# A change to a kernel

A Trainium2 kernel in raw Bass. Each change is traced through the code before it is run; then its result is given, and at the end why.

## The inputs

From the reference program:

~~~python
D_MODEL = 1024
BATCH = 1
SEQ = 256
DEPTH = 1
HQ_A = 8
HKV_A = 2
DH_A = 64
WINDOW = 128
BLOCK_A = 128
H_B = 4
DK_B = 128
DV_B = 256
GK_RANK = 16
GATE_NORMALIZER = 16.0
CHUNK_B = 64
SUB_B = 16
D_FF = 2816
CONV_W = 3
EPS = 1e-6
QA_W = HQ_A * DH_A
KVA_W = HKV_A * DH_A
QKB_W = H_B * DK_B
VB_W = H_B * DV_B
SPLITS = (QA_W, KVA_W, KVA_W, QKB_W, QKB_W, VB_W, VB_W, GK_RANK, D_MODEL, D_MODEL)
IN_W = QA_W + 2 * KVA_W + 2 * QKB_W + 2 * VB_W + GK_RANK + 2 * D_MODEL
DEPTH_2 = 2
N_EVEN = (DEPTH_2 + 1) // 2
N_ODD = DEPTH_2 // 2
POOL_WINDOWS = (2, 4, 8, 16)
POOL_GROUPS = len(POOL_WINDOWS)
POOL_GROUP_DIM = D_MODEL // POOL_GROUPS
SSM_EXPAND = 2
SSM_D_INNER = SSM_EXPAND * D_MODEL
SSM_HEAD_DIM = 64
SSM_N_HEADS = SSM_D_INNER // SSM_HEAD_DIM
SSM_N_GROUPS = 8
SSM_HEADS_PER_GROUP = SSM_N_HEADS // SSM_N_GROUPS
SSM_D_STATE = 128
SSM_CONV = 4
SSM_CHUNK = 128
SSM_BC_DIM = SSM_N_GROUPS * SSM_D_STATE
SSM_CONV_DIM = SSM_D_INNER + 2 * SSM_BC_DIM
N_EXPERTS = 8
def setup_inputs(seed=0):
    out = dict(first_inputs(seed))
    for name, value in second_inputs(seed + 1).items():
        if name != "x":
            out[name + "_2"] = value
    return out
def setup_inputs(seed=0):
    import zlib
    import numpy as np
    out = dict(_drawn_inputs(seed))
    spreads = {}
    factors = {'q_norm_g': 2.897, 'k_norm_g': 3.176, 'sinks': 9.761, 'conv_b': 2.866}
    for name, (base, spread) in spreads.items():
        noise = np.random.default_rng([zlib.crc32(name.encode()), seed]).standard_normal(out[name].shape)
        drawn = base * np.exp(spread * noise) if base else spread * noise
        out[name] = jnp.asarray(drawn.astype(out[name].dtype))
    for name, factor in factors.items():
        out[name] = (out[name] * factor).astype(out[name].dtype)
    return out
~~~

## The kernel

This version passes the check below. Parts that the changes do not touch are left out, as marked.

~~~python
import concourse.bass as bass
from concourse import mybir
from contextlib import ExitStack
F32 = mybir.dt.float32
F32R = mybir.dt.float32r
BF16 = mybir.dt.bfloat16
I32 = mybir.dt.int32
ALU = mybir.AluOpType
ACT = mybir.ActivationFunctionType
AX = mybir.AxisListType
P = 128
S = 256
T = S // P
D = 1024
DC = D // P
# ... lines 16 to 24 left out
C_GA = C_GK + GKR
# ... lines 26 to 30 left out
DI, BC, NH, NG, HPG, HD = 2048, 1024, 32, 8, 4, 64
XBC = DI + 2 * BC
XBCC = XBC // P
# ... lines 34 to 36 left out
UC = 2048
RAW, SPL = 6, 3
WB = 512
def schedule():
    first, at = {}, 0
# ... lines 42 to 46 left out
UNIT = schedule()
# ... lines 48 to 59 left out
def bcast(ap, axis, n):
    a = ap.unsqueeze(axis)
    shape = list(a.shape)
    shape[axis] = n
    return a.to_broadcast(shape)
def block_kernel(nc, I, out, stop="all"):
    ctx = ExitStack()
    with ctx:
# ... lines 68 to 88 left out
        w_hi = sb("w_hi", [P, SPL, UC], F32R)
        w_lo = sb("w_lo", [P, SPL, UC], F32R)
        a0_hl = sb("a0", [P, DC, 2, S], F32R)
        a0_hi, a0_lo = a0_hl[:, :, 0], a0_hl[:, :, 1]
        A1_AT = 212480
# ... lines 94 to 102 left out
        stat = sb("stat", [P, 64])
        sm = sb("sm", [P, 9, T * NH])
# ... lines 105 to 115 left out
        ident, upper, lower, ones = (cst[:, k * P:(k + 1) * P] for k in range(4))
# ... lines 117 to 140 left out
        ps = [ctx.enter_context(nc.psum_tensor(f"ps{b}", [P, 512], F32)) for b in range(8)]
        raw_full = [sem(f"raw_full{k}") for k in range(RAW)]
        hi_done, lo_done, unit_used = sem("hi_done"), sem("lo_done"), sem("unit_used")
# ... lines 144 to 156 left out
            def link(self, ins):
                self.n += 1
                ins.then_inc(self.sem, 1)
                self.eng.wait_ge(self.sem, self.base * self.per + self.n)
# ... lines 161 to 177 left out
        def split_hi(act, u, rounds=0):
            if u >= LAST:
                return
            act.wait_ge(raw_full[u % RAW], 16 * rounds + 16 * (u // RAW + 1))
            if u >= SPL:
                act.wait_ge(unit_used, RAW * rounds + u - SPL + 1)
            for part in (slice(0, UC // 2), slice(UC // 2, UC)):
                nc.scalar.activation(w_hi[:, u % SPL, part], raw[:, u % RAW, part], ACT.Copy).then_inc(hi_done, 1)
        def split_lo(dve, u, rounds=0, halves=(0, 1)):
            if u >= LAST:
                return
            for n in halves:
                part = slice(n * (UC // 2), (n + 1) * (UC // 2))
                dve.wait_ge(hi_done, 2 * RAW * rounds + 2 * u + n + 1)
                last = nc.vector.tensor_tensor(w_lo[:, u % SPL, part], raw[:, u % RAW, part],
                                               w_hi[:, u % SPL, part].bitcast(F32), ALU.subtract)
            if 1 in halves:
                last.then_inc(lo_done, 1)
        def mm3(o, lh, ll, rh, rl, start, stop):
            nc.tensor.matmul(o, lh, rh, start=start, stop=False, skip_group_check=True)
            nc.tensor.matmul(o, lh, rl, start=False, stop=False, skip_group_check=True)
            return nc.tensor.matmul(o, ll, rh, start=False, stop=stop, skip_group_check=True)
        def mm_rows(pe, u, banks, rounds=0, n=WB, halves=(0, 1), turn=None, middle=None):
            for half in halves:
                if u + half == 0:
                    pe.wait_ge(lo_first, 1)
                else:
                    pe.wait_ge(lo_done, RAW * rounds + u + half + 1)
                slot = (u + half) % SPL
                for k in range(4):
                    kc = 4 * half + k
                    if u + half == 0 and k == 2:
                        pe.wait_ge(lo_done, 1)
                    if turn:
                        pe.wait_ge(turn_lo, 2 * TURN[turn] + kc + 1)
                    for t in range(T):
                        cols = slice(k * n, (k + 1) * n)
                        last = mm3(banks[t][:, 0:n], a0_hi[:, kc, t * P:(t + 1) * P], a0_lo[:, kc, t * P:(t + 1) * P],
                                   w_hi[:, slot, cols], w_lo[:, slot, cols], kc == 0, kc == DC - 1)
                    if middle and k == 1:
                        middle()
                last.then_inc(unit_used, 1)
        def mm_cols(pe, u, outs, rounds=0, n=WB, turn=None, middle=None):
            for half in range(2):
                if half and middle:
                    middle()
                pe.wait_ge(lo_done, RAW * rounds + u + half + 1)
                slot = (u + half) % SPL
                for k in range(4):
# ... lines 227 to 229 left out
                    for f in range(n // P):
                        cols = slice(k * n + f * P, k * n + (f + 1) * P)
                        last = mm3(outs[f], w_hi[:, slot, cols], w_lo[:, slot, cols], a0_hi[:, kc, :], a0_lo[:, kc, :],
                                   kc == 0 and f % 2 == 0, kc == DC - 1)
                last.then_inc(unit_used, 1)
        def mm_down(pe, u, src_hi, src_lo, banks, first, last_one, rounds=0, tiles=T, nk=2, second_tile=None):
            pe.wait_ge(lo_done, RAW * rounds + u + 1)
            slot = u % SPL
            for k in range(nk):
                for t in range(tiles):
# ... lines 240 to 242 left out
                    for half in range(2):
                        cols = slice(k * D + half * 512, k * D + (half + 1) * 512)
                        mm = mm3(banks[2 * t + half][:, :], lh, ll, w_hi[:, slot, cols], w_lo[:, slot, cols],
                                 first and k == 0, last_one and k == nk - 1)
            mm.then_inc(unit_used, 1)
        def mm_down_last(pe, u, src_hi, src_lo, banks, nk=2):
            pe.wait_ge(lo_done, u + 1)
            slot = u % SPL
            for t in range(T):
                for k in range(nk):
                    lh, ll = src_hi[:, k, t * P:(t + 1) * P], src_lo[:, k, t * P:(t + 1) * P]
                    for half in range(2):
                        cols = slice(k * D + half * 512, k * D + (half + 1) * 512)
                        mm = mm3(banks[2 * t + half][:, :], lh, ll, w_hi[:, slot, cols], w_lo[:, slot, cols],
                                 False, k == nk - 1)
                mm.then_inc(unit_used if t else tile_done, 1)
# ... lines 259 to 308 left out
        def turn_act(act, name, dst_hi, chunks, bank=0):
# ... lines 310 to 321 left out
        def turn_dve(dve, name, dst_hi, dst_lo, chunks, bank=0):
            for b in range(chunks // 2):
                dve.wait_ge(turn_hi, 2 * (TURN[name] + b + 1))
                nc.vector.tensor_tensor(dst_lo(2 * b, 2), ps[bank + b][:, :].rearrange("p (c s) -> p c s", c=2),
                                        dst_hi(2 * b, 2).bitcast(F32), ALU.subtract).then_inc(turn_lo, 2)
        def turn_gain_dve(dve, name, dst_hi, dst_lo, chunks, gain, first=0):
            for c in range(first, chunks):
                dve.wait_ge(turn_hi, 2 * TURN[name] + c + 1)
                g = gain(c)
                nc.vector.scalar_tensor_tensor(dst_lo(c, 1), turn_at(name, c), vec[:, g:g + 1], dst_hi(c, 1).bitcast(F32),
                                               ALU.mult, ALU.subtract).then_inc(turn_lo, 1)
# ... lines 333 to 366 left out
        def halves(v, lv):
            m = 64 >> lv
            pairs = v.rearrange("p h (b r) -> p (h b) r", r=2 * m)
            return pairs[:, :, 0:m], pairs[:, :, m:2 * m], pairs[:, :, m - 1:m].to_broadcast([P, HB * P // (2 * m), m])
# ... lines 371 to 378 left out
        cv = region(0, XBCC, S)
        zs = region(0, T, DI)
        xs = region(8192, T, DI)
        s_b0 = region(12288, NG, P)
        s_ex = (region(13312, HPG, P), region(13824, HPG, P), gla[:, 0, 0])
        s_cb = region(14336, P)
# ... lines 385 to 390 stand in the diff
            return cv[:, 4 * b:4 * b + 4, :]
        def cv_dyn(i, b):
            return arena[:, bass.ds(i * (12 * S) + 4 * b * S, 4 * S)].rearrange("p (c s) -> p c s", c=4)
        def xt_dst(r):
            if r < 8:
                return xs[:, r // 4, (r % 4) * 512:(r % 4 + 1) * 512]
            return s_b0[:, 4 * (r - 8):4 * (r - 8) + 4, :].rearrange("p g n -> p (g n)")
        Z_BANKS = (4, 6, 4, 6)
        SCAT = (0, 1, 6, 7)
        m_xT = region(0, DC, S)
        m_p, m_pt = region(2048, T, P), region(2304, T, P)
        y_row = region(1024, D)
        y_back = [[region(TMP + t * D, D) for t in range(T)], [region(9216 + t * D, D) for t in range(T)]]
        m_sg, m_act, m_y = region(4096, 512), region(4608, 512), region(5120, D)
        m_row = m_y
        m_rt = region(6144, 24, T * NE)
        m_tok, m_gate = m_rt[:, 19, 0:T], m_rt[:, 21, 0:1]
        m_one = a0_hi[:, 0:T, P:S]
# ... lines 409 to 427 left out
        sd_y, sd_l, sd_dta, sd_acs, sd_te, sd_ex = (sem("sd_" + k) for k in ("y", "l", "dta", "acs", "te", "ex"))
        c_vec, c_tap, c_one, c_two, c_conv, c_silu = (sem("c_" + k) for k in ("vec", "tap", "one", "two", "conv", "silu"))
        xt_ps, xt_act, xt_dve, zs_done = sem("xt_ps"), sem("xt_act"), sem("xt_dve"), sem("zs_done")
        st_skip, st_xd, st_seg, st_ex, st_cb, st_w, st_y, st_s, st_sc, st_acc = (
            sem("st_" + k) for k in ("skip", "xd", "seg", "ex", "cb", "w", "y", "s", "sc", "acc"))
        sy_gated, sy_done = sem("sy_gated"), sem("sy_done")
        r_T, r_h, r_hd, r_w, r_sel, r_first, r_lg, r_m, r_e, r_rank, r_tab, r_pos = (
            sem("r_" + k) for k in ("T", "h", "hd", "w", "sel", "first", "lg", "m", "e", "rank", "tab", "pos"))
# ... lines 436 to 442 left out
        def _(pool):
            n = [0]
            def link(ins):
                n[0] += 1
                ins.then_inc(s_const, 1)
                pool.wait_ge(s_const, n[0])
# ... lines 449 to 476 left out
            for n in range(T * LEVELS):
# ... lines 478 to 482 left out
                nc.gpsimd.tensor_tensor(to_right, right, middle, ALU.subtract).then_inc(gl_d, 1)
            pool.wait_ge(at_o, 4)
            nc.gpsimd.tensor_tensor(g_kd, g_b[:, 0, :, P - 1:P].to_broadcast([P, HB, P]), g_b[:, 0],
                                    ALU.subtract).then_inc(gl_i, 1)
            if level >= PHASES.index("pool"):
                pool.wait_ge(x_new, UPD["mix"])
                K = Chain(pool, "band_chain")
                for g in range(4):
# ... lines 491 to 505 left out
                    nc.gpsimd.tensor_tensor(first, first, ident, ALU.subtract).then_inc(pl_ready, 1)
                pool.dma_start(p_scale, I["pool_scale_2"].to_broadcast([P, D])).then_inc(pool_in, 16)
            if level >= 4:
                pool.dma_start(token_rows[S:S + P, :].rearrange("p (a n) -> p a n", n=64),
                               bcast(pad[:, 0:64], 1, D // 64)).then_inc(rows_out, 16)
# ... lines 511 to 519 left out
                pool.dma_start(result_rows.rearrange("(i p) d -> i p d", p=P),
                               bcast(token_rows[S:S + P, :], 0, MAX_TASKS)).then_inc(y_out, 16)
                pool.wait_ge(sd_dta, 1)
# ... lines 523 to 526 left out
                for k in range(2 * NG):
                    g, t = k // 2, k % 2
                    heads = slice(t * NH + HPG * g, t * NH + HPG * (g + 1))
                    xv = xs[:, t, g * 256:(g + 1) * 256].rearrange("p (r e) -> p r e", r=HPG)
                    if k >= 2:
                        pool.wait_ge(st_y, k - 1)
                    nc.gpsimd.tensor_tensor(s_xd[k % 2], xv, bcast(dt[:, heads], 2, HD), ALU.mult).then_inc(st_xd, 1)
                    pool.wait_ge(st_xd, 3 * g + (1 if t == 0 else 3))
                    if t == 0:
                        if g:
                            pool.wait_ge(st_s, g)
                        nc.gpsimd.tensor_tensor(s_xe, s_xd[0], bcast(tend[:, heads], 2, HD), ALU.mult).then_inc(st_xd, 1)
                    nc.gpsimd.tensor_tensor(xv, xv, bcast(d_skip[:, HPG * g:HPG * (g + 1)], 2, HD),
                                            ALU.mult).then_inc(st_skip, 1)
            if level >= PHASES.index("all"):
                pool.wait_ge(sq_sum, 12)
                pool.dma_start(moe_g, I["moe_norm_w_2"].to_broadcast([P, D])).then_inc(s_moe_g, 16)
                pool.wait_ge(x_new, UPD["ssd"])
                pool.dma_start(fin_w, I["final_norm_w_2"].unsqueeze(0).to_broadcast([P, D])).then_inc(pool_in, 16)
# ... lines 546 to 577 left out
        def _(sp):
# ... lines 579 to 619 left out
            def ffn(f):
# ... lines 621 to 624 left out
                with sp.Fori(0, STEPS // 2) as i:
                    for p in range(2):
                        u = u0 + 2 + 3 * p
                        cols = bass.ds(i * 512 + 256 * (1 + p), 256)
# ... lines 629 to 694 left out
        def _(act):
# ... lines 696 to 779 left out
            for w in range(24):
# ... lines 781 to 827 left out
                if w % 2:
                    i = w // 2
                    cols = block_cols(i)
                    act.wait_ge(unit_used, used(u0 + w))
# ... lines 832 to 848 left out
            def ffn(f):
# ... lines 850 to 866 left out
                def part(dst, bank, u, rounds, done):
                    act.wait_ge(unit_used, used(u, rounds))
# ... lines 869 to 933 left out
            if level >= 4:
                D0, X0, Z0, O0 = UNIT["dt"], UNIT["xbc"], UNIT["z"], UNIT["sout"]
# ... lines 936 to 945 left out
                def conv_block(b, rounds, blk, chunk):
                    split_hi(act, X0 + 2 * b + 3, rounds)
                    act.wait_ge(unit_used, used(X0 + 2 * b + 1, rounds))
# ... lines 949 to 970 left out
                def z_out(b):
                    act.wait_ge(unit_used, used(Z0 + 2 * b + 1))
                    for t in range(T):
                        last = nc.scalar.activation(zs[:, t, b * WB:(b + 1) * WB], ps[Z_BANKS[b] + t][:, :], ACT.Silu)
                    last.then_inc(zs_done, 1)
                def decays(k):
# ... lines 977 to 980 left out
                    for r in range(HPG):
                        hd = t * NH + HPG * g + r
                        last = nc.scalar.activation(s_ex[k % 3][:, r, :], ps[k % 2][:, r * P:(r + 1) * P], ACT.Relu,
                                                    scale=-1.0, bias=acs[:, hd:hd + 1])
                    C.link(last)
                    nc.scalar.activation(s_ex[k % 3], s_ex[k % 3], ACT.Exp, scale=-1.0).then_inc(st_ex, 1)
                for b in range(3):
                    split_hi(act, Z0 + 2 * b + 3)
                    split_hi(act, Z0 + 2 * b + 4)
# ... lines 990 to 1004 stand in the diff
                split_hi(act, O0 + 4)
                turn_gain_act(act, "y", chunks_two(a0_hi, a1_hi), 2 * DC, lambda c: V_GN + c, DC)
                split_hi(act, O0 + 5)
                sqrt_table(act)
                for t in range(T):
                    C.link(nc.scalar.activation(ssd_junk, xs[:, t, :], ACT.Square, accum_out=ss[:, t:t + 1]))
                nc.scalar.activation(sd, ss, ACT.Sqrt, scale=1.0 / DI, bias=SSM_EPS).then_inc(sq_sum, T)
                for u in range(6, 10):
                    split_hi(act, O0 + u)
            if level >= 5:
# ... lines 1015 to 1037 left out
                def gate_up_hi(n):
                    split_hi(act, M0, n)
                    split_hi(act, M0 + 1, n)
                    act.wait_ge(unit_used, RAW * n + M0)
# ... lines 1042 to 1044 left out
                def task_hi(i, more):
# ... lines 1046 to 1063 left out
                    for k in range(2):
                        if k == 0:
                            act.wait_ge(m_half, i + 1)
                        else:
                            act.wait_ge(unit_used, RAW * n + (M0 + 6))
# ... lines 1069 to 1074 left out
                def first_silu(n, first=False):
# ... lines 1076 to 1078 left out
                    act.wait_ge(unit_used, used(M0 + 1, n))
# ... lines 1080 to 1096 left out
        def _(dve):
# ... lines 1098 to 1101 left out
            nc.vector.tensor_tensor(w_lo[:, 0, 0:UC // 2], raw[:, 0, 0:UC // 2], w_hi[:, 0, 0:UC // 2].bitcast(F32),
                                    ALU.subtract).then_inc(lo_first, 1)
            turn_gain_dve(dve, "mix", chunks_of(a0_hi), chunks_of(a0_lo), 4, lambda c: V_MIX + c, 2)
            dve.wait_ge(hi_done, 2)
            nc.vector.tensor_tensor(w_lo[:, 0, UC // 2:UC], raw[:, 0, UC // 2:UC], w_hi[:, 0, UC // 2:UC].bitcast(F32),
                                    ALU.subtract).then_inc(lo_done, 1)
# ... lines 1108 to 1125 left out
            def at_maximum(step):
# ... lines 1127 to 1138 left out
                nc.vector.tensor_tensor(at_sink[step], sinks[:, 4 * j:4 * j + 4], at_neg[step],
                                        ALU.add).then_inc(at_m, 1)
            def at_divide(t):
# ... lines 1142 to 1145 left out
                nc.vector.tensor_tensor(ya[:, t, :].rearrange("p (h d) -> p h d", d=DH),
                                        ps[AT_OUT][:, :].rearrange("p (h d) -> p h d", d=DH),
                                        bcast(rs, 2, DH), ALU.mult).then_inc(at_y, 1)
            def at_squares():
# ... lines 1150 to 1153 left out
                nc.vector.tensor_reduce(stat[:, 8:28].rearrange("p (t h) -> p t h", t=T),
                                        at_sq.rearrange("p t (h d) -> p t h d", d=DH), AX.X, ALU.add).then_inc(at_ss, 1)
# ... lines 1156 to 1172 left out
            def gl_diag(t):
                dve.wait_ge(gl_a, t + 1)
                nc.vector.tensor_tensor(g_acc[:, t], ps[7][:, :].rearrange("p (h i) -> p h i", h=HB),
                                        bcast(ident, 1, HB), ALU.mult).then_inc(gl_m, 1)
# ... lines 1177 to 1199 left out
            for w in range(24):
# ... lines 1201 to 1244 left out
                if w % 2:
                    i = w // 2
                    cols = block_cols(i)
                    dve.wait_ge(unit_used, used(u0 + w))
# ... lines 1249 to 1258 left out
            dve.wait_ge(unit_used, used(u0 + 1))
            for t in range(T):
                for half in range(2):
                    cols = slice(C_GA + half * 512, C_GA + (half + 1) * 512)
# ... lines 1263 to 1269 left out
            for t in range(T):
                if t == 0:
                    dve.wait_ge(tile_done, 1)
                else:
                    dve.wait_ge(unit_used, used(UNIT["wb"] + 3))
                for half in range(2):
# ... lines 1276 to 1278 left out
                    nc.vector.tensor_tensor(merged[:, t, at], merged[:, t, at], gb, ALU.add).then_inc(br_m, 1)
# ... lines 1280 to 1282 left out
            def update(u_last, n, factor=False):
                for t in range(T):
                    if t == 0:
                        dve.wait_ge(tile_done, n)
                    else:
                        dve.wait_ge(unit_used, used(u_last))
                    for half in range(2):
                        at = slice(half * 512, (half + 1) * 512)
                        if factor:
                            nc.vector.scalar_tensor_tensor(x[:, t, at], ps[4 + 2 * t + half][:, :], rstd[:, t:t + 1],
                                                           x[:, t, at], ALU.mult, ALU.add).then_inc(x_new, 1)
                        else:
                            nc.vector.tensor_tensor(x[:, t, at], x[:, t, at], ps[4 + 2 * t + half][:, :],
                                                    ALU.add).then_inc(x_new, 1)
            update(UNIT["wo"] + 3, 2)
            def ffn(f):
                u0 = UNIT[f"ffn{f}"]
                for c in range(DC):
                    dve.wait_ge(turn_hi, 2 * TURN[f"ffn{f}"] + 2 * (c // 2) + 2)
                    g = (V_FFN if f == 0 else V_DENSE) + c
                    nc.vector.scalar_tensor_tensor(a0_lo[:, c, :], raw_turn(c), vec[:, g:g + 1], a0_hi[:, c, :].bitcast(F32),
                                                   ALU.mult, ALU.subtract).then_inc(turn_lo, 1)
# ... lines 1305 to 1316 left out
                def gate(j, u, rounds):
# ... lines 1318 to 1324 left out
                    nc.vector.tensor_tensor(f_g, f_g, bcast(f_rstd, 1, 2), ALU.mult).then_inc(f_gate, 1)
# ... lines 1326 to 1345 left out
                def product_lo(j, at):
                    dve.wait_ge(f_hi, STEPS * f + j + 1)
                    nc.vector.tensor_tensor(a1_lo[:, at:at + 2, :], f_p, a1_hi[:, at:at + 2, :].bitcast(F32),
                                            ALU.subtract).then_inc(f_lo, 1)
# ... lines 1350 to 1389 left out
            if level >= 2:
                norm_dve(dve, "pool", C)
                turn_gain_dve(dve, "pooled", chunks_of(a1_hi), chunks_of(a1_lo), DC, lambda c: V_POOL + c)
                for half in range(2):
                    if half:
                        split_lo(dve, UNIT["ffn1"] + 1, 0, (0,))
                    for t in range(T):
# ... lines 1397 to 1400 left out
                        else:
                            dve.wait_ge(unit_used, used(UNIT["pool"]))
                        at = slice(half * 512, (half + 1) * 512)
                        nc.vector.tensor_tensor(x[:, t, at], x[:, t, at], ps[4 + 2 * t + half][:, :],
                                                ALU.add).then_inc(x_new, 1)
            if level >= 3:
                ffn(1)
            if level >= 4:
                D0, X0, Z0, O0 = UNIT["dt"], UNIT["xbc"], UNIT["z"], UNIT["sout"]
                norm_dve(dve, "ssd", C)
                turn_gain_dve(dve, "ssd", chunks_of(a0_hi), chunks_of(a0_lo), DC, lambda c: V_SSD + c)
                dve.wait_ge(unit_used, used(D0))
                nc.vector.tensor_copy(dt_raw[0:NH, :], ps[6][0:NH, 0:S]).then_inc(sd_raw, 1)
                split_lo(dve, X0 + 1)
                split_lo(dve, X0 + 2)
                dve.wait_ge(sd_T, 1)
                nc.vector.tensor_tensor(lgt.rearrange("p (t h) -> p t h", t=T),
                                        ps[6][:, S:S + T * NH].rearrange("p (t h) -> p t h", t=T),
# ... lines 1419 to 1427 stand in the diff
                    nc.vector.tensor_copy(taps[:, 4, 0:4], vec[:, bass.ds(blk * 4 + V_SCB, 4)]).then_inc(c_vec, 1)
                def conv_block(b, rounds, blk):
                    split_lo(dve, X0 + 2 * b + 3, rounds)
                    dve.wait_ge(c_vec, blk + 1)
                    for tap, done in ((2, c_one), (1, c_two), (0, c_conv)):
                        sh = SCONV - 1 - tap
                        for fc in range(4):
# ... lines 1435 to 1438 left out
                            last = nc.vector.scalar_tensor_tensor(
                                o, ps[2 * (b % 3) + fc // 2][:, col:col + S - sh], taps[:, tap, fc:fc + 1], o,
                                ALU.mult, ALU.add)
                        last.then_inc(done, 1)
                        if tap:
                            dve.wait_ge(done, blk + 1)
                    split_lo(dve, X0 + 2 * b + 4, rounds)
                    if b < 7:
# ... lines 1447 to 1456 stand in the diff
                    conv_block(b, 0, b)
                for r in range(1, 10, 2):
                    dve.wait_ge(xt_ps, r + 1)
                    nc.vector.tensor_copy(xt_dst(r), ps[r % 4][:, :]).then_inc(xt_dve, 1)
                for u in range(3, 9):
                    split_lo(dve, Z0 + u)
                dve.wait_ge(sd_ex, 1)
                def accumulate(k):
                    g, t = k // 2, k % 2
                    heads = slice(t * NH + HPG * g, t * NH + HPG * (g + 1))
# ... lines 1467 to 1473 stand in the diff
                                                   ALU.add)
                    if t:
                        C.link(last)
                        last = nc.vector.tensor_tensor(xv, xv, before, ALU.add)
                    last.then_inc(st_acc, 1)
                    dve.wait_ge(st_acc, k + 1)
                    zv = zs[:, t, g * 256:(g + 1) * 256].rearrange("p (r e) -> p r e", r=HPG)
                    nc.vector.tensor_tensor(xv, xv, zv, ALU.mult).then_inc(st_gate, 1)
                def weights(k):
                    dve.wait_ge(st_seg, k + 1)
                    if k:
                        dve.wait_ge(st_w, k)
                    nc.vector.tensor_tensor(s_cb, ps[2 + k % 2][:, 0:P], upper, ALU.mult).then_inc(st_cb, 1)
                    dve.wait_ge(st_ex, k + 1)
                    dve.wait_ge(st_cb, k + 1)
# ... lines 1489 to 1497 stand in the diff
                    if k + 2 < 2 * NG:
                        weights(k + 2)
                turn_gain_dve(dve, "y", chunks_two(a0_hi, a1_hi), chunks_two(a0_lo, a1_lo), DC, lambda c: V_GN + c, 2)
                split_lo(dve, O0 + 2)
                split_lo(dve, O0 + 3)
                split_lo(dve, O0 + 4)
                turn_gain_dve(dve, "y", chunks_two(a0_hi, a1_hi), chunks_two(a0_lo, a1_lo), 2 * DC, lambda c: V_GN + c, DC)
                for u in range(5, 10):
                    split_lo(dve, O0 + u)
                nc.vector.tensor_tensor(wr[:, :, :], wr[:, :, :], bcast(vec[:, V_MOE:V_MOE + DC], 2, NE), ALU.mult).then_inc(r_w, 1)
# ... lines 1508 to 1510 left out
                for t in range(T):
                    if t == 0:
                        dve.wait_ge(tile_done, 6)
                    else:
                        dve.wait_ge(unit_used, used(O0 + 7))
                    for half in range(2):
                        at = slice(half * 512, (half + 1) * 512)
                        nc.vector.scalar_tensor_tensor(x[:, t, at], ps[4 + 2 * t + half][:, :], rstd[:, t:t + 1], x[:, t, at],
                                                       ALU.mult, ALU.add).then_inc(x_new, 1)
            if level >= 5:
# ... lines 1521 to 1560 left out
                nc.vector.tensor_tensor(R[5], R[2], R[4], ALU.add).then_inc(r_sel, 1)
                nc.vector.tensor_tensor(e21, m2, m1, ALU.subtract).then_inc(r_m, 1)
# ... lines 1563 to 1602 left out
                def tokens_lo(i):
                    for b in range(2):
                        dve.wait_ge(m_ahi, 2 * i + b + 1)
                        nc.vector.tensor_tensor(a0_lo[:, 4 * b:4 * b + 4, 0:P],
                                                ps[6 + b][:, :].rearrange("p (c s) -> p c s", c=4),
                                                a0_hi[:, 4 * b:4 * b + 4, 0:P].bitcast(F32),
                                                ALU.subtract).then_inc(m_alo, 1)
                def product_lo(n, at=0):
                    dve.wait_ge(m_phi, n + 1)
                    nc.vector.tensor_tensor(a1_lo[:, at:at + 4, 0:P], ps[0][:, :].rearrange("p (c s) -> p c s", c=4),
                                            a1_hi[:, at:at + 4, 0:P].bitcast(F32), ALU.subtract).then_inc(m_plo, 1)
                def product(n, up_used):
                    dve.wait_ge(m_silu, n + 1)
                    dve.wait_ge(unit_used, up_used)
# ... lines 1617 to 1646 left out
                def result_lo(i):
                    for k in range(2):
                        dve.wait_ge(m_yhi, 2 * i + k + 1)
                        nc.vector.scalar_tensor_tensor(y_lo[:, 4 * k:4 * k + 4, :],
                                                       ps[4 + k][:, :].rearrange("p (c s) -> p c s", c=4), m_gate,
                                                       y_hi[:, 4 * k:4 * k + 4, :].bitcast(F32),
                                                       ALU.mult, ALU.subtract).then_inc(m_y_done, 1)
# ... lines 1654 to 1693 left out
        def _(pe):
# ... lines 1695 to 1892 left out
            for w in range(24):
                i = w // 2
                cols = block_cols(i)
# ... lines 1896 to 1933 left out
            def mm_pair(u, bank, rounds=0, turn=None):
                pe.wait_ge(lo_done, RAW * rounds + u + 1)
# ... lines 1936 to 1946 left out
                last.then_inc(unit_used, 1)
# ... lines 1948 to 1984 left out
            if level >= 2:
# ... lines 1986 to 1999 left out
                pe.wait_ge(lo_done, u + 1)
                for g, t, done in ((0, 0, None), (0, 1, None), (1, 0, pl_half), (1, 1, pl_half), (2, 0, None), (3, 0, tile_done),
                                   (2, 1, None), (3, 1, unit_used)):
                    pe.wait_ge(turn_lo, 2 * TURN["pooled"] + 2 * g + 2)
                    for k in range(2):
                        c = 2 * g + k
                        cols = slice(c * 256, (c + 1) * 256)
# ... lines 2007 to 2013 left out
            if level >= 4:
                D0, X0, Z0, O0 = UNIT["dt"], UNIT["xbc"], UNIT["z"], UNIT["sout"]
                busy(0, 14)
                turn_norm_pe(pe, "ssd", turned)
                pe.wait_ge(lo_done, D0 + 1)
                for kc in range(DC):
                    pe.wait_ge(turn_lo, 2 * TURN["ssd"] + kc + 1)
                    cols = slice(kc * NH, (kc + 1) * NH)
                    last = mm3(ps[6][0:NH, 0:S], w_hi[:, D0 % SPL, cols], w_lo[:, D0 % SPL, cols], a0_hi[:, kc, :],
                               a0_lo[:, kc, :], kc == 0, kc == DC - 1)
                last.then_inc(unit_used, 1)
                def turn_dt():
                    pe.wait_ge(sd_raw, 1)
                    for t in range(T):
                        last = nc.tensor.transpose(ps[6][:, S + t * NH:S + (t + 1) * NH], dt_raw[0:NH, t * P:(t + 1) * P],
                                                   ident[0:NH, 0:NH])
                    last.then_inc(sd_T, 1)
                pairs = [two_to_a_bank(2 * b) for b in range(3)]
                for b in range(3):
                    mm_cols(pe, X0 + 2 * b, pairs[b], middle=turn_dt if b == 0 else None)
                with pe.Fori(1, 2) as i:
                    for b in range(3):
                        pe.wait_ge(c_conv, 3 * i + (b - 2))
# ... lines 2037 to 2043 stand in the diff
                pe.wait_ge(c_conv, 6)
                mm_rows(pe, Z0, ps[4:6])
                pe.wait_ge(c_silu, 8)
                for r in range(10):
                    if r >= 4:
                        pe.wait_ge(xt_dve if r % 2 else xt_act, (r - 4) // 2 + 1)
                    t, c0 = (r // 4, 4 * (r % 4)) if r < 8 else (0, 16 + 4 * (r - 8))
                    for c in range(4):
                        last = nc.tensor.transpose(ps[r % 4][:, c * P:(c + 1) * P], cv[:, c0 + c, t * P:(t + 1) * P], ident)
                    last.then_inc(xt_ps, 1)
                pe.wait_ge(sd_te, 1)
                mm_rows(pe, Z0 + 2, ps[6:8])
                pe.wait_ge(zs_done, 1)
                mm_rows(pe, Z0 + 4, ps[4:6])
                pe.wait_ge(xt_act, 5)
                pe.wait_ge(xt_dve, 5)
                def tile_weights(k):
                    g, t = k // 2, k % 2
# ... lines 2062 to 2076 stand in the diff
                    pe.wait_ge(st_xd, 3 * g + (1 if t == 0 else 3))
                    if t:
# ... lines 2079 to 2085 stand in the diff
                        pe.wait_ge(st_acc, k - 1)
                    for r in range(HPG):
# ... lines 2088 to 2097 stand in the diff
                        tile_state(k // 2)
                    if k + 2 < 2 * NG:
# ... lines 2100 to 2111 stand in the diff
                        pe.wait_ge(st_gate, 2 * NG)
                        turn_gain_pe(pe, "y", xs, 2 * DC, (1,))
                    pe.wait_ge(turn_lo, 2 * (TURN["y"] + k + 1))
                    hi, lo = (a0_hi, a0_lo) if k < 4 else (a1_hi, a1_lo)
                    at = slice(2 * (k % 4), 2 * (k % 4) + 2)
                    if k < 7:
                        mm_down(pe, O0 + k, hi[:, at], lo[:, at], ps[4:8], k == 0, False)
                    else:
                        mm_down_last(pe, O0 + k, hi[:, at], lo[:, at], ps[4:8])
            if level >= 5:
                M0 = UNIT["moe"]
                for t in range(T):
                    pe.wait_ge(x_new, UPD["ssd"] - 2 + 2 * t)
                    for b in range(2):
                        for c in range(4):
                            last = nc.tensor.transpose(ps[2 * t + b][:, c * P:(c + 1) * P],
                                                       x[:, t, (4 * b + c) * P:(4 * b + c + 1) * P], ident)
# ... lines 2129 to 2162 left out
                def project(u, bank, rounds, tokens=None):
                    for half in range(2):
                        if tokens is not None:
                            pe.wait_ge(m_alo, 2 * tokens + half + 1)
                        pe.wait_ge(lo_done, RAW * rounds + (M0 + u + half + 1))
                        slot = (M0 + u + half) % SPL
                        for k in range(4):
                            kc = 4 * half + k
                            cols = slice(k * WB, (k + 1) * WB)
                            last = mm3(bank[:, :], a0_hi[:, kc, 0:P], a0_lo[:, kc, 0:P], w_hi[:, slot, cols],
                                       w_lo[:, slot, cols], kc == 0, kc == DC - 1)
                        last.then_inc(unit_used, 1)
# ... lines 2175 to 2179 left out
                def down_by_half(u, src_hi, src_lo, rounds):
                    pe.wait_ge(lo_done, RAW * rounds + u + 1)
                    slot = u % SPL
                    for half in range(2):
                        for k in range(2):
                            cols = slice(k * D + half * 512, k * D + (half + 1) * 512)
                            mm = mm3(ps[4 + half][:, :], src_hi[:, k, 0:P], src_lo[:, k, 0:P], w_hi[:, slot, cols],
                                     w_lo[:, slot, cols], False, k == 1)
                        mm.then_inc(unit_used if half else m_half, 1)
# ... lines 2189 to 2219 left out
                def scatter():
                    pe.wait_ge(m_pk, 2)
                    for half in range(2):
                        pe.wait_ge(m_y_done, half + 1)
                        for t in range(T):
                            cols = slice(4 * half, 4 * half + 4)
# ... lines 2226 to 2265 left out
~~~

## The check

Each version is built for the chip and then run in the instruction-level simulator with its race detector on. The run must end, and the outputs must be finite and agree with the reference within bounds. A version can fail by a data race, a semaphore race, a deadlock, NaN or inf, wrong values, a read of memory that it has not written, or a refusal by the build. The simulator fills memory that was never written with NaN and refuses most reads of bytes that still belong to an earlier tile.

## Change 1, to the kernel above

~~~diff
--- before.py
+++ after.py
@@ -385,6 +385,11 @@
         s_xd, s_xe, s_st = (region(14464, HPG, HD), region(14720, HPG, HD)), region(14976, HPG, HD), region(15232, HPG, HD)
         ssd_junk = region(13312, DI)
         (dt, dta, acs, eacs, tend, ea, dskip2, lgt, lg2) = (sm[:, k, :] for k in range(9))
+        acs_rows = nc.alloc_sbuf_tensor_at("acs_rows", [P, P], F32R, offset=A1_AT + 4 * 1024)
+        acs_blocks = nc.alloc_sbuf_tensor_at("acs_blocks", [P, HPG, P], F32R, offset=A1_AT + 4 * 512)
+        pick_group = nc.alloc_sbuf_tensor_at("pick_group", [P, 2 * NG], F32R, offset=A1_AT + 4 * 1152)
+        dta_twice = sm[:, 7:9, :].rearrange("p a h -> p (a h)")
+        in_group = stat[:, 8:8 + HPG]
         c_acc = region(13312, 4, S)
         dt_raw = region(15000, S)
         def cv_at(b):
@@ -990,15 +995,17 @@
                     z_out(b)
                 decays(0)
                 decays(1)
-                split_hi(act, O0 + 1)
-                z_out(3)
                 for k in range(2 * NG):
                     if k % 2 == 0:
                         act.wait_ge(st_s, k // 2 + 1)
-                        nc.scalar.activation(s_st, ps[6][:, 0:256].rearrange("p (r e) -> p r e", r=HPG),
+                        nc.scalar.activation(s_st, ps[5][:, 256:512].rearrange("p (r e) -> p r e", r=HPG),
                                              ACT.Copy).then_inc(st_sc, 1)
                     if k + 2 < 2 * NG:
                         decays(k + 2)
+                    if k == 5:
+                        split_hi(act, O0 + 1)
+                    if k == 8:
+                        z_out(3)
                 turn_gain_act(act, "y", chunks_two(a0_hi, a1_hi), DC, lambda c: V_GN + c)
                 split_hi(act, O0 + 2)
                 split_hi(act, O0 + 3)
@@ -1419,9 +1426,10 @@
                                         bcast(dt_bias, 1, T), ALU.add).then_inc(sd_y, 1)
                 dve.wait_ge(sd_l, 1)
                 C.link(nc.vector.scalar_tensor_tensor(dt, lgt, 0.0, lg2, ALU.max, ALU.add))
-                nc.vector.scalar_tensor_tensor(dta.rearrange("p (t h) -> p t h", t=T),
-                                               dt.rearrange("p (t h) -> p t h", t=T), -1.0, bcast(ea[:, 0:NH], 1, T),
-                                               ALU.mult, ALU.mult).then_inc(sd_dta, 1)
+                C.link(nc.vector.scalar_tensor_tensor(dta.rearrange("p (t h) -> p t h", t=T),
+                                                      dt.rearrange("p (t h) -> p t h", t=T), -1.0, bcast(ea[:, 0:NH], 1, T),
+                                                      ALU.mult, ALU.mult))
+                nc.vector.tensor_copy(sm[:, 7:9, :], bcast(dta, 1, 2)).then_inc(sd_dta, 1)
                 def block_taps(blk):
                     for w in range(SCONV):
                         nc.vector.tensor_copy(taps[:, w, 0:4], vec[:, bass.ds(blk * 4 + (V_SCW + w * XBCC), 4)])
@@ -1447,10 +1455,18 @@
                         dve.wait_ge(c_conv, blk + 1)
                         block_taps(blk + 1)
                 block_taps(0)
+                nc.vector.tensor_reduce(in_group, ident.rearrange("p (k r) -> p r k", r=HPG), AX.X, ALU.add)
+                C.link(nc.vector.tensor_reduce(stat[:, 16:32], ident.rearrange("p (a k r) -> p k a r", a=2, r=HPG), AX.XY, ALU.add))
+                nc.vector.tensor_copy(pick_group[:, :], stat[:, 16:32])
                 with dve.Fori(0, 2) as i:
                     for b in range(3):
                         conv_block(b, i, 3 * i + b)
                 dve.wait_ge(sd_acs, 1)
+                acsT = ps[7][:, P:2 * P]
+                C.link(nc.vector.tensor_copy(acs_rows[:, :], acsT))
+                C.link(nc.vector.tensor_tensor(acs_rows[64:P, :], acsT[64:P, :], acs_rows[64:P, :].bitcast(F32), ALU.subtract))
+                nc.vector.tensor_tensor(acs_blocks[:, :, :], bcast(acs_rows[:, :].bitcast(F32), 1, HPG), bcast(in_group, 2, P),
+                                        ALU.mult)
                 C.link(nc.vector.tensor_copy(acs, ps[7][:, 0:64]))
                 nc.vector.tensor_tensor(tend, ps[7][:, 64:128], acs, ALU.subtract).then_inc(sd_te, 1)
                 for b in range(6, 8):
@@ -1467,7 +1483,7 @@
                     xv = xs[:, t, g * 256:(g + 1) * 256].rearrange("p (r e) -> p r e", r=HPG)
                     dve.wait_ge(st_y, k + 1)
                     dve.wait_ge(st_skip, k + 1)
-                    before = ps[7][:, 0:256].rearrange("p (r e) -> p r e", r=HPG)
+                    before = ps[4][:, 256:512].rearrange("p (r e) -> p r e", r=HPG)
                     if t:
                         nc.vector.tensor_tensor(before, before, bcast(eacs[:, heads], 2, HD), ALU.mult)
                     last = nc.vector.tensor_tensor(xv, xv, ps[4 + k % 2][:, 0:256].rearrange("p (r e) -> p r e", r=HPG),
@@ -1489,9 +1505,12 @@
                     nc.vector.tensor_tensor(s_ex[k % 3], s_ex[k % 3], bcast(s_cb, 1, HPG), ALU.mult).then_inc(st_w, 1)
                 weights(0)
                 weights(1)
-                split_lo(dve, O0 + 1)
-                dve.wait_ge(zs_done, 4)
+                dve.wait_ge(zs_done, 3)
                 for k in range(2 * NG):
+                    if k == 7:
+                        split_lo(dve, O0 + 1)
+                    if k == 12:
+                        dve.wait_ge(zs_done, 4)
                     if k == 2 * NG - 1:
                         turn_gain_dve(dve, "y", chunks_two(a0_hi, a1_hi), chunks_two(a0_lo, a1_lo), 2, lambda c: V_GN + c)
                     accumulate(k)
@@ -2037,7 +2056,8 @@
                         mm_cols(pe, X0 + 2 * b, pairs[b], i)
                 pe.wait_ge(sd_dta, 1)
                 nc.tensor.matmul(ps[7][:, 0:64], upper, dta, start=True, stop=True)
-                nc.tensor.matmul(ps[7][:, 64:128], ones, dta, start=True, stop=True).then_inc(sd_acs, 1)
+                nc.tensor.matmul(ps[7][:, 64:128], ones, dta, start=True, stop=True)
+                nc.tensor.matmul(ps[7][:, P:2 * P], dta_twice, upper, start=True, stop=True).then_inc(sd_acs, 1)
                 for b in range(6, 8):
                     pe.wait_ge(c_conv, b - 2)
                     mm_cols(pe, X0 + 2 * b, pairs[b % 3])
@@ -2062,15 +2082,14 @@
                     if k >= 2:
                         pe.wait_ge(st_ex, k - 1)
                         pe.wait_ge(st_cb, k - 1)
-                    for r in range(HPG):
-                        hd = t * NH + HPG * g + r
-                        nc.tensor.matmul(ps[k % 2][:, r * P:(r + 1) * P], dta[:, hd:hd + 1].to_broadcast([P, P]), upper,
-                                         start=True, stop=True)
+                    at = NG * t + g
+                    nc.tensor.matmul(ps[k % 2][:, :], pick_group[:, at:at + 1].to_broadcast([P, P]),
+                                     acs_blocks.rearrange("p r i -> p (r i)"), start=True, stop=True)
                     nc.tensor.matmul(ps[2 + k % 2][:, 0:P], cv[:, 16 + g, t * P:(t + 1) * P],
                                      cv[:, 24 + g, t * P:(t + 1) * P], start=True, stop=True).then_inc(st_seg, 1)
                 def tile_state(g):
                     pe.wait_ge(st_xd, 3 * g + 2)
-                    nc.tensor.matmul(ps[6][:, 0:256], s_b0[:, g, :], s_xe.rearrange("p r e -> p (r e)"),
+                    nc.tensor.matmul(ps[5][:, 256:512], s_b0[:, g, :], s_xe.rearrange("p r e -> p (r e)"),
                                      start=True, stop=True).then_inc(st_s, 1)
                 def tile_output(k):
                     g, t = k // 2, k % 2
@@ -2079,7 +2098,7 @@
                         pe.wait_ge(st_sc, g + 1)
                         if g:
                             pe.wait_ge(st_acc, k - 1)
-                        nc.tensor.matmul(ps[7][:, 0:256], cv[:, 24 + g, P:S], s_st.rearrange("p r e -> p (r e)"),
+                        nc.tensor.matmul(ps[4][:, 256:512], cv[:, 24 + g, P:S], s_st.rearrange("p r e -> p (r e)"),
                                          start=True, stop=True)
                     pe.wait_ge(st_w, k + 1)
                     if k >= 2:
@@ -2088,10 +2107,21 @@
                         last = nc.tensor.matmul(ps[4 + k % 2][:, r * HD:(r + 1) * HD], s_ex[k % 3][:, r, :], s_xd[k % 2][:, r, :],
                                                 start=True, stop=True)
                     last.then_inc(st_y, 1)
+                def gate_columns(n):
+                    half, k = n // 4, n % 4
+                    if k == 0:
+                        pe.wait_ge(lo_done, Z0 + 6 + half + 1)
+                    cols = slice(k * WB, (k + 1) * WB)
+                    for t in range(T):
+                        last = mm3(ps[6 + t][:, :], a0_hi[:, n, t * P:(t + 1) * P], a0_lo[:, n, t * P:(t + 1) * P],
+                                   w_hi[:, (Z0 + 6 + half) % SPL, cols], w_lo[:, (Z0 + 6 + half) % SPL, cols],
+                                   n == 0, n == DC - 1)
+                    if k == 3:
+                        last.then_inc(unit_used, 1)
                 tile_weights(0)
                 tile_weights(1)
                 pe.wait_ge(zs_done, 2)
-                mm_rows(pe, Z0 + 6, ps[6:8])
+                gate_columns(0)
                 pe.wait_ge(zs_done, 3)
                 for k in range(2 * NG):
                     if k and k % 2 == 0:
@@ -2100,12 +2130,14 @@
                         tile_weights(k + 2)
                     tile_output(k)
                     if k == 0:
-                        pe.wait_ge(zs_done, 4)
                         tile_state(0)
+                    if k + 1 < DC:
+                        gate_columns(k + 1)
                     if k == 2 * NG - 2:
                         pe.wait_ge(st_gate, 8)
                         turn_gain_pe(pe, "y", xs, 2 * DC, (0,), (0, 1))
                 turn_gain_pe(pe, "y", xs, 2 * DC, (0,), (2, 3))
+                pe.wait_ge(zs_done, 4)
                 pe.wait_ge(st_acc, 2 * NG)
                 for k in range(8):
                     if k == 2:
~~~

### Trace

1. The hunks, in order.
- H1: new fixed-address tensors `acs_blocks`, `acs_rows`, `pick_group` (F32R, at `A1_AT` + 2048, 4096, 4608 bytes); views `dta_twice` (`sm` rows 7:9) and `in_group` (`stat[:, 8:12]`).
- H2 (ScalarE): the `s_st` copy reads `ps[5][:, 256:512]` instead of `ps[6][:, 0:256]`; `split_hi(O0+1)` moves to k = 5, `z_out(3)` to k = 8.
- H3 (VectorE): `dta` is chained, copied twice into `sm[:, 7:9]`, and the copy carries `sd_dta`.
- H4 (VectorE): two reductions of `ident`, a copy to `pick_group`; after `sd_acs`, `acs_rows` and `acs_blocks` from `ps[7][:, 128:256]`.
- H5: `before` moves from `ps[7][:, 0:256]` to `ps[4][:, 256:512]`.
- H6: `zs_done` wait 4 becomes 3; `split_lo(O0+1)` at k = 7; `zs_done >= 4` at k = 12.
- H7 (TensorE): a third matmul into `ps[7][:, 128:256]` carries `sd_acs`.
- H8: one matmul replaces four in `tile_weights`; `tile_state` writes `ps[5][:, 256:512]`.
- H9: the state product writes `ps[4][:, 256:512]`.
- H10: `gate_columns(n)` replaces `mm_rows(pe, Z0 + 6, ps[6:8])`.
- H11: `gate_columns(k + 1)` in the loop; the `zs_done >= 4` wait moves behind the loop.

2. H1, bytes. `acs_blocks` is 4 × 128 × 4 = 2048 bytes, at 2048..4096; `acs_rows` 4096..4608; `pick_group` 64 bytes, 4608..4672. They are disjoint. They alias the `A1_AT` area, whose other tensors are placed in lines left out.

3. H3. Rows 7 and 8 are `lgt` and `lg2`. Their last printed reader is the linked `dt` instruction, and `dta` is linked before the copy reads it. Both hazards close at `C.link`.

4. H4, H7, H8, values. With `dta_twice` as `lhsT` (128 × 128) and `upper` as `rhs`, partition m holds the running sum of head m % 64. Rows 0..63 keep the rounded part, rows 64..127 the remainder; both inputs of the subtraction start at partition 64 and only one is in PSUM. `in_group[p, r]` is 1 where p % 4 = r. `pick_group[p, k]` is 1 where (p % 64) // 4 = k. For `at = 8t + g` the selected heads are 32t + 4g + r, which equals `hd`. The 512 output columns fill one bank. `pick_group` and `acs_blocks` reach TensorE through `pe.wait_ge(sd_te, 1)`, whose increment follows the linked `acs` copy. The unlinked `in_group` reduction has a linked instruction behind it. The arithmetic matches.

5. H6, H10, H11, counts. `gate_columns` increments `unit_used` at n = 3 (after k = 2) and n = 7 (after k = 6): two, as `mm_rows` did. Slots: O0 = Z0 + 8 is the reading given by `range(3, 9)` covering Z0+8 and the next split being O0+1. `split_hi(O0+1)` then needs `unit_used >= Z0 + 7`, given at n = 3; ScalarE asks at k = 5. TensorE's k ≤ 2 work needs nothing from ScalarE's k = 5, so no cycle. `z_out(3)` at k = 8 needs n = 7, after TensorE's k = 6, which needs `st_w >= 7` from `decays(6)` issued at k = 4. `z_out(3)` fills columns 1536..2047, groups 6 and 7, first read at k = 12 where the wait stands. These waits can all be met.

6. Banks 6 and 7. `gate_columns(0)` follows `zs_done >= 2`, as the old call did, and the loop's printed users of these banks have moved away. The later overwrite is behind `zs_done >= 4`, provided `turn_gain_pe(..., (0,), ...)` avoids banks 6 and 7; its lines are left out.

7. H5, H9, bank 4. For odd k the product into `ps[4][:, 256:512]` waits `st_acc >= k - 1`. k = 1 has g = 0 and no such wait; k = 3 waits `st_acc >= 2`; k = 15 waits 14. In each case `accumulate(k - 1)`, which reads `ps[4][:, 0:256]` and gives `st_acc = k`, is not covered. Does another wait before this matmul cover it? For k = 1: `tile_weights(3)` waits `st_ex >= 2` and `st_cb >= 2`, given by `decays(1)` and `weights(1)`, both before `accumulate(0)`. `st_xd >= 3` comes from GpSimd's k = 1 instruction, which has no `st_y` wait below k = 2. `st_sc >= 1` comes from ScalarE's copy after `st_s >= 1`. None carries VectorE's completion of `accumulate(0)`. `accumulate(0)` is released by `st_y >= 1`, from `tile_output(0)`; TensorE then runs `tile_state(0)`, `gate_columns(1)`, `tile_weights(3)` and this write. So a TensorE write and a VectorE read of bank 4, all four quadrants, are unordered. The Trainium skill, "PSUM — Partial Sum Buffer", states that two engines in one bank and quadrant collide even on disjoint columns, so columns 256:512 against 0:256 give no protection. The old target was bank 7, where `st_acc >= k - 1` covered the previous reader.

8. H2, H8, bank 5, TensorE against VectorE. `tile_state(1)` at k = 2 writes `ps[5][:, 256:512]` after `st_xd >= 5`. That count comes from GpSimd's k = 2, behind `st_y >= 1` and `st_s >= 1` only. `accumulate(1)` reads `ps[5][:, 0:256]` once `st_y >= 2`, which `tile_output(1)` has just given. Only `gate_columns(2)` lies between, and its wait applies at n = 0 and 4. No `st_acc >= 2` precedes the write: the last such wait, at k = 1, is absent. The same gap stands at k = 4 (`st_acc >= 2` known, 4 needed) and k = 14. A second unordered pair.

9. Bank 5, ScalarE against VectorE. At k = 2 ScalarE reads `ps[5][:, 256:512]` after `st_s >= 2`, which by step 8 does not imply that `accumulate(1)` has finished with bank 5. The same page counts a read against a read as a collision. ScalarE against TensorE's `tile_output(1)` write is closed by `pe.wait_ge(st_sc, g + 1)`. The first use, `tile_state(0)`, follows `zs_done >= 3`, which ends `z_out(2)`'s reads of banks 4 and 5.

10. Accumulation bits. Every matmul into banks 4 and 5 in the loop has `start=True, stop=True`; a start clears bits, not data, so the other half keeps its values. The open groups in banks 6 and 7 see no other printed start. No wrong sum follows here.

11. Byte-level order. `tile_output(2)` rewrites `ps[4][:, 0:256]` after `st_acc >= 1`; `before` at k = 3 is rewritten after `st_acc >= 2`; `ps[5][:, 256:512]` is rewritten after `st_sc`. Same-byte hazards close, leaving only the bank-level ones.

12. Weighing. Values, counts and same-byte order hold on the printed lines; a refusal over the F32R broadcast operand is not supported by any printed rule. The missing order in steps 7 to 9 is independent of schedule, first at k = 1: the TensorE write to `ps[4][:, 256:512]` against `accumulate(0)`'s read of bank 4, then bank 5 at k = 2. The forecast is a data race in the form of a PSUM bank conflict.

Verdict before the run: it fails with a data race (chance of passing: 17 in 100).

### Result

The version failed with a data race.

~~~text
PsumBankConflict: PSUM bank conflict (core 0): PE WRITE(ps4) and the earlier DVE READ(ps4) both use PSUM bank 4, partitions 0-31, and nothing orders them: the earlier instruction is DVE instruction #869 and engine PE is only synchronized with DVE instructions through #867.
Prior Instruction I-3996 : DVE TensorTensor wait:S[st_skip]>=1 out=[dt.float32@arena_set+8192:[[15504, 128], [1, 256]]] in=[dt.float32@arena_set+8192:[[15504, 128], [1, 256]], dt.float32@ps4_set:[[512, 128], [1, 256]]] op=AluOpType.add  update:S[st_acc]++1
Current Instruction I-8334 :  PE Matmult wait:S[st_sc]>=1 out=[dt.float32@ps4_set+256:[[512, 128], [1, 256]]] in=[dt.float32@arena_set+15232:[[15504, 128], [1, 256]], dt.float32@arena_set+6272:[[15504, 128], [1, 128]]] start_tensor_calc=True stop_tensor_calc=True tile_size=(128, 128) tile_position=(0, 0) 
~~~

## Trying a fix

Step 7 found it: DVE #869 is `accumulate(0)`'s add reading `ps4`, PE I-8334 the k = 1 write at `ps4+256`, and PE knows DVE only through #867. Waits must cover `accumulate(k - 1)`; steps 8 and 9's bank 5 gap needs one in `tile_state`.

~~~diff
--- before.py
+++ after.py
@@ -2090,4 +2090,6 @@
                 def tile_state(g):
                     pe.wait_ge(st_xd, 3 * g + 2)
+                    if g:
+                        pe.wait_ge(st_acc, 2 * g)
                     nc.tensor.matmul(ps[5][:, 256:512], s_b0[:, g, :], s_xe.rearrange("p r e -> p (r e)"),
                                      start=True, stop=True).then_inc(st_s, 1)
@@ -2097,6 +2099,5 @@
                     if t:
                         pe.wait_ge(st_sc, g + 1)
-                        if g:
-                            pe.wait_ge(st_acc, k - 1)
+                        pe.wait_ge(st_acc, k)
                         nc.tensor.matmul(ps[4][:, 256:512], cv[:, 24 + g, P:S], s_st.rearrange("p r e -> p (r e)"),
                                          start=True, stop=True)
~~~

Odd k waits for `accumulate(k - 1)`. `tile_state(g)` waits for `accumulate(2 * g - 1)`, which also orders ScalarE's bank 5 read and the next even `tile_output` write to bank 4. Neither accumulate needs later TensorE work: the preceding `weights` uses segments already issued, and `accumulate(14)` precedes the final gain turn. No deadlock appears on the printed lines. The main risk is a hidden fault in aliased `A1_AT` bytes or the left-out turn helpers. Chance of passing: 77 in 100.

The patched version passed the check.

The pass shows the new waits meet no deadlock, and that aliasing and values hold on the checked inputs; the patched version was not run on a chip. The patch cures the fault. It gives up the overlap of the state matmuls with the previous accumulate. The wait in `tile_state` also holds back `tile_weights(k + 2)` behind it; no run tested that hunk alone. The remaining `st_acc >= k - 1` wait in `tile_output` is now implied.

## Why change 1 failed

The rule is that of the Trainium skill, "PSUM — Partial Sum Buffer": two engines in one bank and quadrant must be ordered, even on disjoint columns. Before the change the state product went to bank 7 and the state itself to bank 6, apart from the output banks 4 and 5, so counts sized for two alternating banks were enough.

A run on a chip would be harmed where the two accesses overlap in time: that page reports status 1004 and wrong reads (not run).

The trace in hindsight. The forecast was right, and step 7 decided it. One phrase in step 5 is false: "`st_w >= 7` from `decays(6)`"; `decays(6)` brings `st_ex` to 7, and `weights(6)` brings `st_w` to 7. The no-cycle finding survives. Step 5 inferred O0 = Z0 + 8, since `schedule` is left out; steps 2 and 6 rested on left-out lines. The bank 5 pairs of steps 8 and 9 hold on recount, but no message reports them. Steps 7 and 11 missed one more pair: `tile_output(2)` writes bank 4 after `st_acc >= 1`, while `accumulate(1)` may still use `before` there. In the patched version the wait in `tile_state(1)` orders that too. The build accepts the F32R broadcast operand, as step 12 expected.

To carry over. When a matmul output moves into the unused columns of a PSUM bank that another engine reads or writes in the same quadrants, list that engine's accesses to the bank. For the moved output and for the matmuls that already wrote the bank, check that a wait covers the most recent one, including the first trip where a guard such as `if g` skips the wait. In bank 4 the count sized for two alternating banks (k − 1) is one short once odd and even k both use it.
